# A change to a kernel

A Trainium2 kernel in raw Bass. Each change is traced through the code before it is run; then its result is given, and at the end why.

## The inputs

From the reference program:

~~~python
D_MODEL = 1024
BATCH = 1
SEQ = 128
DEPTH = 2
DEC_BATCH = 1
DEC_SEQ = 256
PAST_LEN = 128
F32 = jnp.float32
GRID_W = 64
N_HEADS = 8
N_KV_HEADS = 2
GQA_GROUP = N_HEADS // N_KV_HEADS
HEAD_DIM = 128
ATTN_W = N_HEADS * HEAD_DIM
KV_W = N_KV_HEADS * HEAD_DIM
WINDOW = 128
Q_BLOCK = 128
BAND = Q_BLOCK + 2 * WINDOW
ROPE_BASE = 10000.0
ROPE_PAIRS_PER_AXIS = HEAD_DIM // 4
D_RNN = 1024
LRU_BLOCKS = 16
LRU_BW = D_RNN // LRU_BLOCKS
LRU_C = 8.0
CONV_W = 4
CONV_LEFT = 2
N_EXPERTS = 16
N_GROUPS = 4
EXPERTS_PER_GROUP = N_EXPERTS // N_GROUPS
TOP_K = 2
D_EXPERT = 512
N_ADA = 6
EPS = 1e-6
IN_SPLITS = [ATTN_W, ATTN_W + KV_W, ATTN_W + 2 * KV_W, ATTN_W + 2 * KV_W + D_RNN,
             ATTN_W + 2 * KV_W + 2 * D_RNN, ATTN_W + 2 * KV_W + 2 * D_RNN + D_MODEL]
IN_COLS = ATTN_W + 2 * KV_W + 2 * D_RNN + 2 * D_MODEL
kernel_name = "hybrid_dit_prefix_swa_rglru_moe_step"
~~~

The reference program's inputs, by name, type and shape:

~~~text
x_prompt: float32 [1, 128, 1024]
x_sample: float32 [1, 256, 1024]
cache_k: float32 [1, 2, 128, 2, 128]
cache_v: float32 [1, 2, 128, 2, 128]
state_h: float32 [1, 2, 2, 1024]
c: float32 [1, 1024]
c_ctx: float32 [1024]
norm1_g: float32 [2, 1024]
norm2_g: float32 [2, 1024]
w_ada: float32 [2, 1024, 6144]
b_ada: float32 [2, 6144]
w_in: float32 [2, 1024, 5632]
conv_w: float32 [2, 4, 1024]
conv_b: float32 [2, 1024]
lru_wa: float32 [2, 2, 16, 64, 64]
lru_ba: float32 [2, 2, 1024]
lru_wx: float32 [2, 2, 16, 64, 64]
lru_bx: float32 [2, 2, 1024]
lru_lambda: float32 [2, 2, 1024]
attn_sink: float32 [2, 8]
w_attn_proj: float32 [2, 1024, 1024]
w_rnn_proj: float32 [2, 1024, 1024]
w_out: float32 [2, 1024, 1024]
router_w: float32 [1024, 16]
router_b: float32 [16]
w_gate_up: float32 [2, 16, 1024, 1024]
w_down: float32 [2, 16, 512, 1024]
final_norm_g: float32 [1024]
~~~

## The kernel

This version passes the check below. Parts that the changes do not touch are left out, as marked.

~~~python
import math
from contextlib import ExitStack
import numpy as np
import concourse.bass as bass
from concourse import mybir
F32 = mybir.dt.float32
F32R = mybir.dt.float32r
U32 = mybir.dt.uint32
I32 = mybir.dt.int32
ALU = mybir.AluOpType
ACT = mybir.ActivationFunctionType
AX = mybir.AxisListType
P = 128
D = 1024
KT = D // P
DEPTH = 2
CTX, LAT = 128, 256
T = CTX + LAT
TT = T // P
HEADS, KVH, HD = 8, 2, 128
GRP = HEADS // KVH
SCALE = HD ** -0.5
# ... lines 23 to 26 left out
EPS = 1e-6
# ... lines 28 to 30 left out
MORE = (2 * T - 1) // CAP
BLOCKS = NE + MORE
SEG = 3
CW = CTX + SEG + LAT
XW = CW + 3
LAT0 = CTX + SEG
# ... lines 37 to 71 left out
        else:
            s = min(range(SLOTS), key=lambda i: max(last[2 * i], last[2 * i + 1]))
            out.append((s, slot_uses[s], sorted({last[2 * s], last[2 * s + 1]})))
            slot_uses[s] += 1
            last[2 * s] = last[2 * s + 1] = n
    return out
CHUNK_SLOT = chunk_slots()
SPLIT = [(kind, n) for kind in ("q", "xr", "gr", "ap", "rp", "wo") for n in range(KT)]
SPLIT_AT = {t: n for n, t in enumerate(SPLIT)}
# ... lines 81 to 86 stand in the diff
ADA_SUM_AFTER = {("rp", 0): (0, 10), ("rp", 4): (0, 11), ("wo", 0): (1, 0), ("wo", 4): (1, 1)}
def gemm_order():
    o = [(0, "ada", c) for c in ADA_START]
    for l in range(DEPTH):
        o += [(l, "k", 0), (l, "k", 1), (l, "kvc", 0), (l, "vl", 0), (l, "vl", 1)]
        for h in range(HEADS):
            o += [(l, "q", h), (l, "krot", h) if h < 2 else (l, "qrot", h - 2)]
            if h % 4 == 3:
                o.append((l, "ada", 4 + h // 4))
# ... lines 96 to 133 left out
G_AT = {g: n for n, g in enumerate(gemm_order())}
T_AT = {g: n for n, g in enumerate(tran_order())}
def build(nc, x_prompt, x_sample, cache_k, cache_v, state_h, c, c_ctx, norm1_g, norm2_g, w_ada, b_ada,
# ... lines 137 to 140 left out
    with ctx:
# ... lines 142 to 145 left out
        def sb_r(name):
            base, shape = sb_at[name]
            return nc.alloc_sbuf_tensor_at(name + "_r", shape, F32R, offset=-(-base // 32) * 32)
        sems = {}
        def S(name):
            if name not in sems:
                sems[name] = ctx.enter_context(nc.semaphore(name))
            return sems[name]
        ring = sb("ring", [P, SLOTS, KT * CHUNK])
        xT = sb("xT", [P, KT, T])
        hT = sb("hT", [P, KT, T])
        parts = sb("parts", [P, 2, KT, T])
        qT = sb("qT", [P, HEADS, T])
        kT = sb("kT", [P, KVH, T])
# ... lines 160 to 166 left out
        gr = sb("gr", [P, KT, T])
        ga = sb("ga", [P, KT, T])
        gb = sb("gb", [P, KT, T])
# ... lines 170 to 172 left out
        before = con[:, 1024:1152]
# ... lines 174 to 181 left out
        ones = sb("ones", [P, P])
# ... lines 183 to 186 left out
        modT = sb("modT", [P, 48, 2])
        modA = sb("modA", [P, 4, KT, 2])
# ... lines 189 to 194 left out
        rs = hyb[:, 0:T]
# ... lines 196 to 199 left out
        gelu_t = tmp[:, 4:6, 0:T]
# ... lines 201 to 211 left out
        lpart = tmp[:, 3, 0:T]
# ... lines 213 to 227 left out
        hTf, xcf, gaf_r, gbf_r, spare_r = flat_r("hT"), flat_r("xc"), flat_r("ga"), flat_r("gb"), sb_r("spare")
# ... lines 229 to 235 left out
        def place(name, after, past=0, dt=F32):
            base = -(-sb_at[after][0] // 32) * 32 + past
            return nc.alloc_sbuf_tensor_at(name, [P, PIECE], dt, offset=base)[:, :]
# ... lines 239 to 241 left out
        high_homes = [("parts", 2 * PIECE * 4), ("xc", 0), ("xc", PIECE * 4), ("hT", 0)]
# ... lines 243 to 251 left out
        all_banks = ctx.enter_context(nc.psum_tensor("bank", [P, 8, 512], F32))
        banks = [all_banks[:, i, :] for i in range(8)]
        TB_pair, SB_pair = all_banks[:, 3:5, :], all_banks[:, 5:7, :]
        G, TB, SB, OB = banks[0:3], banks[3:5], banks[5:7], banks[7]
        out_banks = SB + G
        h2d = nc.dram_tensor("h2_rows", (T, D), F32, kind="Internal").ap()
        yd = nc.dram_tensor("expert_rows", (BLOCKS * CAP, D), F32, kind="Internal").ap()
        def g_ready(eng, g):
            eng.wait_ge(S("gemm_done"), G_AT[g] + 1)
            return G[G_AT[g] % 3]
        def g_free(g):
            return S(f"gbank_read{G_AT[g] % 3}")
        def g_read(eng, g):
            eng.wait_ge(g_free(g), G_AT[g] // 3 + 1)
        def t_ready(eng, g):
            eng.wait_ge(S("tran_done"), T_AT[g] + 1)
            return TB[T_AT[g] % 2]
        def t_free(g):
# ... lines 270 to 275 stand in the diff
            at = SPLIT_AT[kind, n]
            return w_parts[at // EARLY][at % EARLY % PAIRS_OF_PARTS]
        def released(n):
            l, name = CHUNKS[n]
            if CHUNKS[n] in PIECE_AT:
                return S("piece_used"), PIECE_AT[CHUNKS[n]] + 1
            if name.startswith("ada"):
                g = (l, "ada", int(name[3:]))
            elif name == "kv":
# ... lines 285 to 317 left out
        STREAM = [slice(0, CTX), slice(CTX, T)]
        block = ctx.enter_context(nc.Block())
        @block.sync
        def _(sy):
# ... lines 322 to 326 left out
            for t in range(TT):
                src = x_prompt[0] if t == 0 else x_sample[0, (t - 1) * P:t * P, :]
                sy.dma_start(xs[:, t, :], src).then_inc(S(f"x_loaded{t}"), 16)
# ... lines 330 to 368 left out
        def _(pe):
# ... lines 370 to 384 left out
            def product(g, slot, n, rhs, width=T, ready=None):
                bank = g_take(g)
                for k in range(KT):
                    if ready:
                        ready(k)
                    mm = pe.matmul(bank[:, 0:width], slot_kn(slot)[:, k, n * P:(n + 1) * P], rhs(k),
                                   start=(k == 0), stop=(k == KT - 1))
                mm.then_inc(S("gemm_done"), 1)
            def split_product(l, kind, n, high, low):
# ... lines 394 to 396 left out
                for k in range(KT):
                    for i, (w, x) in enumerate(((w_high, high), (w_high, low), (w_low, high))):
                        mm = pe.matmul(bank[:, 0:T], w[:, k, :], x[:, k, :],
# ... lines 400 to 404 left out
                for k in range(KT):
                    g = 32 * (k % 4)
                    mm = pe.matmul(bank[g:g + 32, :], cpad[:, k, :], slot_kn(s)[:, k, :],
                                   start=(k < 4), stop=(k >= 4), tile_position=(0, g))
                mm.then_inc(S("gemm_done"), 1)
            def mod_sum(l, cc):
                g_read(pe, (l, "ada", cc))
                bank = t_take((l, "mod", cc))
                for j in range(4):
                    mm = pe.matmul(bank[:, 2 * j:2 * j + 2], adap[:, cc % 2, j * P:(j + 1) * P], sumsel,
                                   start=(j == 0), stop=(j == 3), skip_group_check=True)
                mm.then_inc(S("tran_done"), 1)
            def square_sum(src, k, cols, count):
                pe.wait_ge(S("sq_ready"), count)
                return pe.matmul(OB[:, cols], ones[:, :], src[:, k, cols], start=(k == 0), stop=(k == KT - 1),
                                 skip_group_check=True)
            def square_sum_tile(base, t):
# ... lines 422 to 431 stand in the diff
            def x_turned_in(t):
                pe.wait_ge(S(f"x_loaded{t}"), 16)
                for i in range(2):
                    n = t * 2 + i
                    if n >= 2:
                        pe.wait_ge(S("x_taken"), n - 1)
                    for k in range(4):
                        kk = i * 4 + k
                        mm = pe.transpose(SB[i][:, k * P:(k + 1) * P], xs[:, t, kk * P:(kk + 1) * P], ident)
# ... lines 441 to 444 left out
            square_sum_tile(0, 0)
            x_turned_in(2)
            modulation(0, 0)
            square_sum_tile(0, 1)
            square_sum_tile(0, 2).then_inc(S("ss_done"), 1)
# ... lines 450 to 459 left out
            for l in range(1, DEPTH):
                vectors_turned(l)
            pe.wait_ge(S("cache_loaded"), DEPTH * 32)
            for l in range(DEPTH):
                bank = t_take((l, "kc", 0))
                for g in range(KVH):
                    mm = pe.transpose(bank[:, g * P:(g + 1) * P], kcache[:, l, g * P:(g + 1) * P], ident)
                mm.then_inc(S("tran_done"), 1)
            for l in range(DEPTH):
# ... lines 469 to 480 stand in the diff
                mm.then_inc(S("gemm_done"), 1)
                for t in range(2):
                    bank = g_take((l, "vl", t))
                    for k in range(KT):
                        mm = pe.matmul(bank[:, 0:256], hT[:, k, (t + 1) * P:(t + 2) * P],
                                       slot_kn(s)[:, k, 256:512], start=(k == 0), stop=(k == KT - 1))
                    mm.then_inc(S("gemm_done"), 1)
                def rotated(kind, i):
                    bank = g_take((l, kind, i))
                    src = kT if kind == "krot" else qT
                    g_read(pe, (l, kind[0], i))
                    pe.matmul(bank[:, 0:LAT], rotm, src[:, i, CTX:T], start=True, stop=True).then_inc(S("gemm_done"), 1)
# ... lines 493 to 511 left out
                def scores(u):
# ... lines 513 to 517 left out
                    if b == 0:
                        pe.matmul(SB[u % 2][:, 0:P], qT[:, h, 0:P], kT[:, g, 0:P], start=True, stop=True)\
# ... lines 520 to 522 left out
                    pe.matmul(SB[u % 2][:, 0:LAT], q, kT[:, g, CTX:T], start=True, stop=True, skip_group_check=True)
                    pe.matmul(SB[u % 2][:, LAT:LATK], q, kcT[:, l, g, :], start=True, stop=True,
# ... lines 525 to 532 left out
                def attend(u):
# ... lines 534 to 541 left out
                    for i, v in enumerate(vals):
                        mm = pe.matmul(OB[:, 0:P], v, pt[:, u % 2, i * P:(i + 1) * P],
# ... lines 544 to 546 left out
                for i in range(3 * KT):
# ... lines 548 to 553 left out
                    else:
                        product((l, kind, i % KT), s, i % 4, h_all)
# ... lines 556 to 560 left out
                    if i >= KT:
# ... lines 562 to 565 left out
                        for which, name in ((0, "gate_a"), (1, "gate_x")):
                            bank = g_take((l, name, n))
                            pe.matmul(bank[:, 0:CW], gatew[:, which, n % 2, :], xc[:, j, :],
# ... lines 569 to 573 left out
                for name, high, low in (("ap", parts_r[:, 0], parts_r[:, 1]), ("rp", qT_r, gr_r),
                                        ("wo", parts_r[:, 0], parts_r[:, 1])):
                    for n in range(KT):
# ... lines 577 to 581 left out
                        if n and name == "wo":
                            square_sum(gr, n - 1, slice(0, T), sq_base + n)
                        for plan, do in ((ADA_SUM_AFTER, mod_sum), (ADA_AFTER, modulation)):
                            if (name, n) in plan and plan[name, n][0] + l < DEPTH:
                                do(l + plan[name, n][0], plan[name, n][1])
                square_sum(gr, KT - 1, slice(0, T), sq_base + KT).then_inc(S("ss_done"), 1)
                if l + 1 < DEPTH:
                    modulation(l + 1, 2)
                    modulation(l + 1, 3)
                    mod_sum(l + 1, 2)
# ... lines 592 to 599 stand in the diff
                mm.then_inc(S("gemm_done"), 1)
                def h2_rows(i):
                    bank = t_take((l, "h2", i))
                    for k in range(4):
                        mm = pe.transpose(bank[:, k * P:(k + 1) * P], hT[:, i % 2 * 4 + k, i // 2 * P:(i // 2 + 1) * P], ident)
                    mm.then_inc(S("tran_done"), 1)
                h2_rows(0)
                h2_rows(1)
                bank = t_take((l, "logit", 0))
# ... lines 609 to 620 left out
                for t in range(TT + 1):
                    for i in range(min(t + 1, TT)):
                        lhs = before if i == t else ones[:, :]
# ... lines 624 to 638 left out
                def gate_up(slots, xt, done):
# ... lines 640 to 645 left out
                    mm.then_inc(done, 1)
                def down(slot, at, done):
                    for n in range(2):
                        for k in range(4):
                            mm = pe.matmul(SB[n][0:CAP, :], at[:, k, 0:CAP], slot_wide(slot)[:, k, n * 512:(n + 1) * 512],
                                           start=(k == 0), stop=(k == 3))
                    mm.then_inc(done, 1)
                def split_piece(name, out, high, low, q, pieces):
# ... lines 654 to 656 left out
                    for n in range(2):
                        cols = slice(n * 512, (n + 1) * 512)
                        for k in range(2):
                            for i, (x, w) in enumerate(((high, w_high), (low, w_high), (high, w_low))):
                                mm = pe.matmul(out[n], x[:, 2 * q + k, :], w[:, k, cols],
# ... lines 662 to 673 left out
                def gu(e):
                    n = l * NE + e
                    pe.wait_ge(S("xgT_low"), n + 1)
                    if e == 0:
                        done = G_AT[(l, "logits", 0)]
                        for b in range(2):
                            pe.wait_ge(S(f"gbank_read{b}"), len(range(b, done + 1, 3)))
                    for q in range(4):
                        split_piece(f"gu{e}", G, by_k(xgT_high, KT), by_k(xgT_low, KT), q, 4)
                def dn(e):
# ... lines 684 to 687 left out
                    for q in range(2):
                        split_piece(f"dn{e}", SB, by_k(actT_high, 4), by_k(actT_low, 4), q, 2)
                def aturn(e):
                    n = l * NE + e
                    pe.wait_ge(S("act_ready"), n + 1)
                    for k in range(4):
                        mm = pe.transpose(OB[:, k * CAP:(k + 1) * CAP], act[0:CAP, k * P:(k + 1) * P], ident[0:CAP, 0:CAP])
# ... lines 695 to 706 left out
                for b in range(MORE):
                    with pe.If(more > b):
# ... lines 709 to 715 left out
                        for k in range(4):
                            mm = pe.transpose(OB[:, k * CAP:(k + 1) * CAP], act[0:CAP, k * P:(k + 1) * P],
# ... lines 718 to 723 left out
                def combined(t):
                    pe.wait_ge(S("diag_ready"), l + 1)
                    pe.wait_ge(S(f"back{t}"), 32 * (l + 1))
                    for i in range(2):
                        g = (l, "comb", t * 2 + i)
                        if t == 0:
                            pe.wait_ge(S("xgT_low"), (l + 1) * NE)
                            bank = TB[T_AT[g] % 2]
                        else:
                            bank = t_take(g)
                        for k in range(4):
                            kk = i * 4 + k
                            for pick in range(2):
                                mm = pe.matmul(bank[:, k * P:(k + 1) * P], yg[t][pick][:, kk * P:(kk + 1) * P],
                                               diag[:, pick * TT + t, :], start=(pick == 0), stop=(pick == 1),
# ... lines 739 to 747 stand in the diff
                    pe.wait_ge(S("sq_ready"), sq_base + KT + t + 1)
                    if t:
                        pe.wait_ge(S("final_rms"), t)
                    for k in range(KT):
                        mm = pe.matmul(OB[:, t:t + 1], hT[:, k, cols], ones[:, 0:1], start=(k == 0), stop=(k == KT - 1),
                                       skip_group_check=True)
                    mm.then_inc(S("final_ss"), 1)
                    pe.wait_ge(S("xg_ready"), t + 1)
                    for i in range(2):
# ... lines 757 to 759 left out
                        for k in range(4):
                            mm = pe.transpose(out_banks[n % len(out_banks)][:, k * P:(k + 1) * P],
                                              xc[:, i * 4 + k, cols], ident)
                        mm.then_inc(S("y_out_turned"), 1)
                for t in range(TT + 1):
                    if t < TT:
                        combined(t)
# ... lines 767 to 769 left out
        def _(ac):
            chain = [0]
            def link(ins):
                chain[0] += 1
                ins.then_inc(S("act_chain"), 1)
                ac.wait_ge(S("act_chain"), chain[0])
            def small_loads(l):
# ... lines 777 to 785 left out
                for which, r0, n, src in rows:
                    ac.dma_start(vrow[r0:r0 + n, l, which, :], src).then_inc(S(f"vec_loaded{l}"), 16)
# ... lines 788 to 790 left out
            ac.activation(cvec[:, :], OB[:, 0:24], ACT.Copy).then_inc(S("cvec_ready"), 1)
            ac.activation(tmp[:, 6, 0:16], OB[:, 0:16], ACT.Tanh, scale=0.5).then_inc(S("cond_tanh"), 1)
            for l in range(DEPTH):
                small_loads(l)
            ac.dma_start(rb[:, :], router_b.rearrange("(a n) -> a n", a=1).broadcast_to([P, NE])).then_inc(S("router_loaded"), 16)
            ac.wait_ge(S("zeroed"), 1)
            ac.dma_start(rw[:, :, 0:NE], router_w.rearrange("(k p) n -> p k n", p=P)).then_inc(S("router_loaded"), 16)
            ac.dma_start(sinkb[:, :, :].rearrange("p l h -> p (l h)"),
                         attn_sink.rearrange("(a l) h -> a (l h)", a=1).broadcast_to([P, DEPTH * HEADS])).then_inc(S("router_loaded"), 16)
# ... lines 800 to 806 left out
            def rms(n):
                ac.wait_ge(S("ss_done"), n + 1)
                ac.activation(rs, OB[:, 0:T], ACT.Sqrt, bias=EPS, scale=1.0 / D).then_inc(S("rms_ready"), 1)
            ada_copy(0, 0)
            rms(0)
# ... lines 812 to 814 left out
            ac.activation(sp[:, 1, :, :], sp[:, 0, :, :], ACT.Exp, scale=-1.0).then_inc(S("lam_exp"), 1)
            for l in range(DEPTH):
# ... lines 817 to 829 left out
                    ac.activation(w_part(kind, n)[0], slot_kn(s)[:, :, n % 4 * P:(n % 4 + 1) * P], ACT.Copy)\
                        .then_inc(S("w_high"), 1)
                def modulated(which):
                    base = (2 * l + which) * KT
                    for k in range(KT):
                        if which == 0 and k % 4 == 0:
                            ac.wait_ge(S("first_mods"), 2 * l + k // 4 + 1)
                        ac.wait_ge(S("xn_ready"), base + k + 1)
                        ac.activation(hT[:, k, CTX:T], hT[:, k, CTX:T], ACT.Identity,
# ... lines 839 to 845 stand in the diff
                def copy_out(g, dst, width):
                    bank = g_ready(ac, g)
                    ac.activation(dst, bank[:, 0:width], ACT.Copy).then_inc(g_free(g), 1)
                for g in range(KVH):
                    copy_out((l, "k", g), kT[:, g, :], T)
                if l:
                    ac.wait_ge(S("cache_stored"), l * 32)
                copy_out((l, "kvc", 0), kvc[:, :], 512)
                for t in range(2):
                    copy_out((l, "vl", t), vl[:, t, :], 256)
                for h in range(HEADS):
                    high_part(h + AHEAD)
                    copy_out((l, "q", h), qT[:, h, :], T)
# ... lines 859 to 864 left out
                for j in range(KT):
# ... lines 866 to 872 left out
                    ac.activation(xp[:, 2:2 + CTX], bank[:, 0:CTX], ACT.Copy)
                    ac.activation(xp[:, 2 + LAT0:2 + CW], bank[:, CTX:T], ACT.Copy).then_inc(g_free((l, "xr", j)), 1)
                    if j % 4 == 3:
                        ada_copy(l, 6 + j // 4)
                def exps(u):
# ... lines 878 to 884 left out
                    ac.activation(pr[:, u % 2, 0:w], SB[u % 2][:, 0:w], ACT.Exp, bias=smx[:, u % 2, 1:2],
                                  scale=SCALE, accum_out=smx[:, u % 2, 2:3])
                    ac.activation(smx[:, u % 2, 3:4], sinkb[:, l, h:h + 1], ACT.Exp, bias=smx[:, u % 2, 1:2])\
# ... lines 888 to 896 left out
                def att_copy(u):
                    h, b = UNITS[u]
                    ac.wait_ge(S("att_done"), l * len(UNITS) + u + 1)
                    ac.activation(qT[:, h, b * P:(b + 1) * P], OB[:, 0:P], ACT.Copy).then_inc(S("att_copied"), 1)
                def lru_tables(n):
# ... lines 902 to 911 left out
                    ac.activation(a, bank[:, 0:CW], ACT.Tanh, bias=hb[:, 0, l, cb:cb + 1], scale=0.5)\
                        .then_inc(g_free((l, "gate_a", n)), 1)
                    bank = g_ready(ac, (l, "gate_x", n))
                    ac.activation(ti, bank[:, 0:CW], ACT.Tanh, bias=hb[:, 1, l, cb:cb + 1], scale=0.5)\
                        .then_inc(g_free((l, "gate_x", n)), 1)
                    g_read(ac, (l, "gate_a", n))
                    ac.activation(th, a, ACT.Tanh, bias=c_log[1], scale=c_log[1])
                    link(ac.activation(a, a, ACT.Exp, bias=c_log[0], scale=c_log[0]))
# ... lines 920 to 922 left out
                def lru_root(n):
                    ac.wait_ge(S("lru_square"), l * 16 + n + 1)
                    th = tmp[:, 2 + n % 2, :]
                    ac.activation(th, th, ACT.Sqrt, scale=0.25).then_inc(S("root_ready"), 1)
                def gelu_tanh(j):
                    ac.wait_ge(S("gelu_arg"), l * KT + j + 1)
                    ac.activation(gelu_t[:, j % 2, :], gelu_t[:, j % 2, :], ACT.Tanh, scale=GELU_C)\
                        .then_inc(S("gelu_tanh"), 1)
                for i in range(3 * KT):
# ... lines 932 to 940 left out
                    if kind == "gr":
                        copy_out((l, kind, j), gr[:, j, :], T)
# ... lines 943 to 948 left out
                    else:
# ... lines 950 to 952 left out
                        ac.activation(dst[:, j, :], bank[:, 0:T], ACT.Tanh, scale=0.5).then_inc(g_free(g), 1)
# ... lines 954 to 970 left out
                rms(2 * l + 1)
# ... lines 972 to 976 left out
                ac.activation(lpart, bank[:, 0:T], ACT.Copy).then_inc(g_free((l, "logits", 0)), 1)
                g_read(ac, (l, "logits", 0))
                ac.nop().then_inc(S("logits_copied"), 1)
                for t in range(TT):
# ... lines 981 to 985 left out
                    if t == 0:
                        bank = t_ready(ac, (l, "logit", 0))
                        ac.activation(rt[:, 0, :, :].rearrange("p t e -> p (t e)"), bank[:, 0:TT * NE], ACT.Exp, scale=-1.0)\
# ... lines 989 to 1009 left out
                def tanh_g(e):
# ... lines 1011 to 1014 left out
                    ac.activation(silu_t[0:CAP, :], G[0][0:CAP, :], ACT.Tanh, scale=0.5).then_inc(S("silu_tanh"), 1)
                def copy_act(e):
                    n = l * NE + e
                    ac.wait_ge(S("act_turned"), n + 1)
                    ac.activation(actT_high, OB[:, :], ACT.Copy).then_inc(S("actT_high"), 1)
# ... lines 1020 to 1063 left out
                for b in range(MORE):
                    with ac.If(more > b):
# ... lines 1066 to 1071 left out
                        ac.activation(silu_t[0:CAP, :], G[0][0:CAP, :], ACT.Tanh, scale=0.5).then_inc(S(f"x_act{l}"), 1)
                        ac.wait_ge(S(f"x_pe{l}"), b * 4 + 3)
                        ac.activation(actT[:, :, 0:CAP], OB[:, 0:4 * CAP].rearrange("p (k c) -> p k c", k=4),
                                      ACT.Copy).then_inc(S(f"x_act{l}"), 1)
                        ac.wait_ge(S(f"x_pe{l}"), b * 4 + 4)
                        if b:
                            ac.wait_ge(S(f"x_stored{l}"), 16 * b)
                        ac.activation(yo[0][0:CAP, 0:512], SB[0][0:CAP, :], ACT.Copy).then_inc(S(f"x_act{l}"), 1)
                        ac.activation(yo[0][0:CAP, 512:1024], SB[1][0:CAP, :], ACT.Copy).then_inc(S(f"x_y_ready{l}"), 1)
                    with ac.Else():
                        ac.nop()
                def squares_of_tile(t):
                    for i in range(2):
                        t_read(ac, (l, "comb", t * 2 + i))
# ... lines 1086 to 1093 stand in the diff
                    ac.activation(rms_c[:, 0, t:t + 1], OB[:, t:t + 1], ACT.Sqrt, bias=EPS, scale=1.0 / D)\
                        .then_inc(S("final_rms"), 1)
                    ac.wait_ge(S("y_out_turned"), 2 * t + 1)
                    ac.wait_ge(S("final_rstd"), t + 1)
                    n = 2 * t
                    ac.activation(y_rows[:, n * 512:(n + 1) * 512], out_banks[n % len(out_banks)][:, :], ACT.Copy,
                                  scale=rms_c[:, 1, t:t + 1]).then_inc(S("y_out_a"), 1)
                    ac.wait_ge(S("y_out_a"), t + 1)
                    dst = y_prompt[0] if t == 0 else y_sample[0, (t - 1) * P:t * P, :]
                    ac.dma_start(dst[:, 0:512], y_rows[:, n * 512:(n + 1) * 512]).then_inc(S("y_out_stored"), 16)
                for t in range(TT + 1):
                    if t < TT:
                        squares_of_tile(t)
# ... lines 1107 to 1112 left out
        def _(ve):
            chain = [0]
            def link(ins):
                chain[0] += 1
                ins.then_inc(S("dve_chain"), 1)
                ve.wait_ge(S("dve_chain"), chain[0])
                return ins
            ve.memset(ones[:, :], 1.0)
# ... lines 1121 to 1130 left out
            def squares_of_tile(t):
                cols = slice(t * P, (t + 1) * P)
                ve.tensor_tensor(hT[:, :, cols], xT[:, :, cols], xT[:, :, cols], ALU.mult).then_inc(S("sq_ready"), 1)
            for t in range(TT):
                for i in range(2):
                    ve.wait_ge(S("x_tran"), t * 2 + i + 1)
                    ve.tensor_copy(xT[:, i * 4:i * 4 + 4, t * P:(t + 1) * P],
                                   SB[i][:, :].rearrange("p (k c) -> p k c", k=4)).then_inc(S("x_taken"), 1)
                ve.wait_ge(S("x_taken"), 2 * t + 2)
                squares_of_tile(t)
# ... lines 1141 to 1156 left out
            def softplus():
                ve.wait_ge(S("lam_exp"), 1)
                link(ve.tensor_scalar(sp_(2), sp_(1), 2.0, None, ALU.add))
                link(ve.reciprocal(sp_(4), sp_(2)))
# ... lines 1161 to 1174 left out
            def mod_add(l, cc):
# ... lines 1176 to 1178 left out
                ve.tensor_tensor(modT[:, cc * 4:cc * 4 + 4, 0], pair[:, :, 0], b, ALU.add)
                ve.tensor_tensor(modT[:, cc * 4:cc * 4 + 4, 1], pair[:, :, 1], b, ALU.add)\
                    .then_inc(t_free((l, "mod", cc)), 1)
                kk = 4 * (cc % 2)
                m = modT[:, cc * 4:cc * 4 + 4, :]
                if cc // 2 in (1, 4):
                    t_read(ve, (l, "mod", cc))
                    g0 = 88 if cc // 2 == 1 else 96
                    g = vec[:, l, 0, g0 + kk:g0 + kk + 4]
                    for st in range(2):
                        link(ve.scalar_tensor_tensor(modA[:, cc // 8, kk:kk + 4, st], m[:, :, st], 1.0, g, ALU.add, ALU.mult))
                elif cc // 2 == 2:
                    t_read(ve, (l, "mod", cc))
                    link(ve.tensor_scalar(modA[:, 2, kk:kk + 4, :], m, 0.5, None, ALU.mult))
                elif cc // 2 == 5:
# ... lines 1194 to 1218 stand in the diff
                    cached_keys()
                    softplus()
                def halves(high, low, src):
                    link(ve.tensor_copy(high, src))
                    return ve.tensor_tensor(low, src, high.bitcast(F32), ALU.subtract)
                def low_part(at):
                    kind, n = SPLIT[at]
                    s, use, _ = CHUNK_SLOT[CHUNK_AT[(l, f"{kind}{n // 4}")]]
                    if l == 0 and at == 2:
                        ve.wait_ge(S("rows_zero"), 16 * MORE)
                    ve.wait_ge(S("w_high"), split_no(l, kind, n) + 1)
                    high, low = w_part(kind, n)
# ... lines 1231 to 1238 stand in the diff
                    low_part(at)
                def rope(kind, i):
                    bank = g_ready(ve, (l, kind, i))
                    x = (kT if kind == "krot" else qT)[:, i, CTX:T]
                    turned = tmp[:, 6, 0:LAT]
                    ve.tensor_tensor(turned, bank[:, 0:LAT], sinT, ALU.mult).then_inc(g_free((l, kind, i)), 1)
                    link(ve.tensor_tensor(x, x, cosT, ALU.mult))
                    g_read(ve, (l, kind, i))
                    link(ve.tensor_tensor(x, x, turned, ALU.add))
# ... lines 1248 to 1272 left out
                def softmax_max(u):
# ... lines 1274 to 1277 left out
                    if b:
                        cols = slice(P, LAT) if b == 1 else slice(0, P)
                        link(ve.tensor_tensor(SB[u % 2][:, cols], SB[u % 2][:, cols], mask[b - 1], ALU.add))
                    link(ve.tensor_reduce(smx[:, u % 2, 0:1], SB[u % 2][:, 0:w], AX.X, ALU.max))
                    ve.tensor_scalar(smx[:, u % 2, 1:2], smx[:, u % 2, 0:1], -SCALE, nsink[:, l, h:h + 1], ALU.mult, ALU.min)\
                        .then_inc(S("max_ready"), 1)
                def softmax_norm(u):
# ... lines 1285 to 1288 left out
                    link(ve.reciprocal(smx[:, u % 2, 5:6], smx[:, u % 2, 4:5]))
# ... lines 1290 to 1295 left out
                def scan(n):
# ... lines 1297 to 1303 left out
                    for st in range(2):
                        cs = slice(0, CTX) if st == 0 else slice(LAT0, CW)
# ... lines 1306 to 1311 left out
                    last = dst[:, CTX - 1:CTX] if d == 0 else dst[:, 0:1]
# ... lines 1313 to 1315 left out
                    if d == 1:
                        for st in range(2):
                            cs = slice(0, CTX) if st == 0 else slice(LAT0, CW)
                            ins = ve.tensor_tensor(th[:, cs], hyb[:, cs], ti[:, cs], ALU.add)
                        link(ins)
                        for st in range(2):
                            cs = slice(0, CTX) if st == 0 else slice(LAT0, CW)
# ... lines 1323 to 1364 left out
                for n in range(KT):
# ... lines 1366 to 1368 left out
                    ve.scalar_tensor_tensor(ga[:, n, :], ga[:, n, :], 1.0, bank[:, 0:T], ALU.add, ALU.mult)\
                        .then_inc(g_free((l, "ap", n)), 1)
                for n in range(KT):
# ... lines 1372 to 1374 left out
                    ve.scalar_tensor_tensor(gb[:, n, :], gb[:, n, :], 1.0, bank[:, 0:T], ALU.add, ALU.mult)\
# ... lines 1376 to 1381 left out
                for n in range(KT):
                    if n + AHEAD < KT:
                        low_part(EARLY + 2 * KT + n + AHEAD)
                    bank = g_ready(ve, (l, "wo", n))
                    for st in range(2):
                        ins = ve.scalar_tensor_tensor(xT[:, n, STREAM[st]], bank[:, STREAM[st]], modA[:, 2, n, st:st + 1],
                                                      xT[:, n, STREAM[st]], ALU.mult, ALU.add)
                    ins.then_inc(g_free((l, "wo", n)), 1)
                    g_read(ve, (l, "wo", n))
# ... lines 1391 to 1397 stand in the diff
                    ve.nop().then_inc(S("first_mods"), 2)
                t_read(ve, (l, "logit", 0))
                R = lambda i: rt[:, i, :, :]
                bc_e = lambda v: v.rearrange("p (a e) -> p a e", a=1).broadcast_to([P, TT, NE])
                link(ve.tensor_scalar(R(0), R(0), 1.0, None, ALU.add))
                link(ve.reciprocal(R(1), R(0)))
                link(ve.tensor_tensor(R(2), R(1), bc_e(rb[:, :]), ALU.add))
                quad = rt[:, 2, :, :].rearrange("p t (g i) -> p (t g) i", i=EG)
                q4 = lambda i: rt4[:, i, :]
# ... lines 1407 to 1418 left out
                bc1 = lambda v, w: v.rearrange("p (t a) -> p t a", a=1).broadcast_to([P, TT, w])
                bg = iota_g.rearrange("p (a g) -> p a g", a=1).broadcast_to([P, TT, NG])
# ... lines 1421 to 1425 left out
                in_grp = rt4[:, 6, :].rearrange("p (g a) -> p g a", a=1).broadcast_to([P, TT * NG, EG])
# ... lines 1427 to 1429 left out
                off = rt4[:, 7, :].rearrange("p (g a) -> p g a", a=1).broadcast_to([P, TT * NG, EG])
# ... lines 1431 to 1445 left out
                both = lambda v: v.rearrange("p (a t) e -> p a t e", a=1).broadcast_to([P, 2, TT, NE])
                both_e = lambda v: v.rearrange("p (a b e) -> p a b e", a=1, b=1).broadcast_to([P, 2, TT, NE])
# ... lines 1448 to 1450 left out
                link(ve.reciprocal(r1(3), r1(2)))
                ve.tensor_tensor(gates[:, :, :], p2(1), r1(3).rearrange("p (a t) -> p a t", a=1).broadcast_to([P, 2, TT]), ALU.mult)
# ... lines 1453 to 1462 left out
                for k in range(2, T // CAP):
# ... lines 1464 to 1467 left out
                link(ve.tensor_tensor_scan(e_upto, ones[:, 0:NE], e_more, 0.0, ALU.mult, ALU.add))
                over_ = first
                for k in range(2, T // CAP):
# ... lines 1471 to 1519 left out
                def act_low(e):
                    ve.wait_ge(S("actT_high"), l * NE + e + 1)
                    ve.tensor_tensor(actT_low, OB[:, :], actT_high.bitcast(F32), ALU.subtract).then_inc(S("actT_low"), 1)
# ... lines 1523 to 1560 left out
                        ve.nop()
                def x_update(t):
                    st = 0 if t == 0 else 1
                    for i in range(2):
                        g = (l, "comb", t * 2 + i)
                        bank = t_ready(ve, g)
                        for k in range(4):
                            kk = i * 4 + k
                            x = xT[:, kk, t * P:(t + 1) * P]
                            ins = ve.scalar_tensor_tensor(x, bank[:, k * P:(k + 1) * P], modA[:, 3, kk, st:st + 1], x,
# ... lines 1571 to 1578 stand in the diff
                    ve.reciprocal(rms_c[:, 1, t:t + 1], rms_c[:, 0, t:t + 1]).then_inc(S("final_rstd"), 1)
                    ve.wait_ge(S("final_rstd"), t + 1)
                    ve.wait_ge(S("y_out_turned"), 2 * t + 2)
                    n = 2 * t + 1
                    ve.tensor_scalar(y_rows[:, n * 512:(n + 1) * 512], out_banks[n % len(out_banks)][:, :],
                                     rms_c[:, 1, t:t + 1], None, ALU.mult).then_inc(S("y_out_b"), 1)
                gain = cvec[:, 16:24].rearrange("p (k a) -> p k a", a=1).broadcast_to([P, KT, P])
                for t in range(TT + 1):
                    if t < TT:
                        x_update(t)
                        for i in range(2):
                            t_read(ve, (l, "comb", 2 * t + i))
                        cols = slice(t * P, (t + 1) * P)
                        ve.tensor_tensor(xc[:, :, cols], xT[:, :, cols], gain, ALU.mult).then_inc(S("xg_ready"), 1)
                    if t:
                        final_half(t - 1)
        @block.gpsimd
        def _(po):
            po.memset(gatew[:, :, :, :], 0.0).then_inc(S("gatew_zero"), 1)
            po.wait_ge(S("gatew_zero"), 1)
            po.wait_ge(S("zeroed"), 1)
            s, use, _ = CHUNK_SLOT[CHUNK_AT[(0, f"ada{ADA_START[-1]}")]]
            po.wait_ge(S(f"w_loaded{s}"), 16 * (use + 1))
            for b in range(MORE):
                row = (NE + b) * CAP
# ... lines 1604 to 1614 stand in the diff
                for n, (d, j) in enumerate(PAIRS):
                    m = l * 16 + n
                    if m >= 2:
                        q = m - 2
                        po.wait_ge(S("gemm_done"), G_AT[(q // 16, "gate_x", q % 16)] + 1)
                    for which, w in enumerate((lru_wa, lru_wx)):
                        for half in range(2):
                            po.dma_start(gatew[half * 64:half * 64 + 64, which, n % 2, half * 64:half * 64 + 64],
                                         w[l, d, 2 * j + half]).then_inc(S(f"gatew_loaded{n % 2}"), 16)
                modulated(1)
                t_read(po, (l, "ids", 0))
                po.wait_ge(S("h2_stored"), (l + 1) * TT * 16)
                def gather(dst, idx, sem):
                    po.indirect_dma_start(out=dst, out_offset=None, in_=h2d[:, :],
                                          in_offset=bass.IndirectOffsetOnAxis(ap=idx, axis=0)).then_inc(sem, 16)
                for e in range(NE):
                    n = l * NE + e
                    if e >= 2:
                        po.wait_ge(S("x_turned"), n - 1)
                    gather(xg[e % 2][0:CAP, :], ids[0:CAP, e:e + 1], S(f"row_gathered{e % 2}"))
                po.wait_ge(S("blocks_known"), l + 1)
                more = po.value_load(nri[0:1, 0:1], min_val=0, max_val=MORE)
                for b in range(MORE):
                    with po.If(more > b):
                        po.wait_ge(S("experts_done"), l + 1)
                        if b:
                            po.wait_ge(S(f"x_pe{l}"), 4 * b)
                        gather(xg[0][0:CAP, :], ids[0:CAP, NE + b:NE + b + 1], S(f"x_gathered{l}"))
                    with po.Else():
                        po.nop()
                po.wait_ge(S("experts_done"), l + 1)
                po.wait_ge(S("blocks_over"), l + 1)
                po.wait_ge(S("rows_zero"), 16 * MORE)
                po.wait_ge(S("places_known"), l + 1)
                for t in range(TT):
                    for pick in range(2):
                        po.indirect_dma_start(out=yg[t][pick], out_offset=None, in_=yd[:, :],
# ... lines 1652 to 1656 left out
_OUTS = [(1, CTX, D), (1, LAT, D), (1, DEPTH, CTX, KVH, HD), (1, DEPTH, CTX, KVH, HD), (1, DEPTH, 2, D)]
def shape_constants():
# ... lines 1659 to 1667 left out
    ang = np.concatenate([ang, ang], 1).T.astype(np.float32)
# ... lines 1669 to 1671 left out
    before = (i < j).astype(np.float32)
# ... lines 1673 to 1677 left out
    tok = np.arange(T).reshape(TT, P).T
# ... lines 1679 to 1698 left out
~~~

## The check

Each version is built for the chip and then run in the instruction-level simulator with its race detector on. The run must end, and the outputs must be finite and agree with the reference within bounds. A version can fail by a data race, a semaphore race, a deadlock, NaN or inf, wrong values, a read of memory that it has not written, or a refusal by the build. The simulator fills memory that was never written with NaN and refuses most reads of bytes that still belong to an earlier tile. The race detector takes semaphore waits and drains, with what follows from them, as order. Queue order serves between TensorE's matmuls and transposes, except in the row-tile case below; on another engine it does not order a compute instruction's write after an earlier compute instruction's read, whatever the distance. It also counts as data races, when nothing orders them, two engines on one PSUM bank and 32-partition quadrant, reads included; two matmuls from different row tiles of one tiling mode into one bank and quadrant; and two Pool instructions in which different Q7 cores both read or both write the same 16 partitions, the cores being counted from each operand's start partition. A wait on an engine's compute instruction covers its earlier compute instructions. Most reads of SBUF or PSUM bytes last written under another tensor's name are refused, padding included.

## Change 1, to the kernel above

~~~diff
--- before.py
+++ after.py
@@ -81,6 +81,7 @@
 EARLY = 3 * KT
 AHEAD = 2
 PAIRS_OF_PARTS = 3
+REST = 2
 UNITS = [(h, b) for h in range(HEADS) for b in range(3)]
 PAIRS = [(d, j) for j in range(KT) for d in range(2)]
 ADA_AFTER = {("ap", 7): (0, 10), ("rp", 3): (0, 11), ("rp", 7): (1, 0), ("wo", 3): (1, 1)}
@@ -270,6 +271,13 @@
             return S(f"tbank_read{T_AT[g] % 2}")
         def t_read(eng, g):
             eng.wait_ge(t_free(g), T_AT[g] // 2 + 1)
+        def h_ready(eng, l, which, k):
+            n = 2 * l + which
+            eng.wait_ge(S("h_ready_a"), n * KT + k + 1)
+            if k < KT - REST:
+                eng.wait_ge(S("h_ready_p"), n * (KT - REST) + k + 1)
+            else:
+                eng.wait_ge(S("h_ready_d"), n * REST + k - (KT - REST) + 1)
         def split_no(l, kind, n):
             return l * len(SPLIT) + SPLIT_AT[kind, n]
         def w_part(kind, n):
@@ -422,10 +430,6 @@
                 for k in range(KT):
                     mm = square_sum(hT, k, slice(t * P, (t + 1) * P), base + t + 1)
                 return mm
-            def square_sum_tiles(base, done):
-                for t in range(TT):
-                    mm = square_sum_tile(base, t)
-                mm.then_inc(done, 1)
             pe.wait_ge(S("const_loaded"), 64)
             pe.transpose(OB[:, 0:24], crow[:, :], ident[0:24, 0:24]).then_inc(S("cond_tran"), 1)
             xs = grf[:, 0:3072].rearrange("p (t n) -> p t n", t=TT)
@@ -469,12 +473,9 @@
                 sq_base = TT + l * (KT + TT)
                 def h_all(k):
                     return hT[:, k, :]
-                def h_ready(k):
-                    pe.wait_ge(S("h_ready_p"), 2 * l * KT + k + 1)
-                    pe.wait_ge(S("h_ready_a"), 2 * l * KT + k + 1)
                 s = weights(l, "kv")
                 for g in range(KVH):
-                    product((l, "k", g), s, g, h_all, ready=None if g else h_ready)
+                    product((l, "k", g), s, g, h_all, ready=None if g else lambda k: h_ready(pe, l, 0, k))
                 bank = g_take((l, "kvc", 0))
                 for k in range(KT):
                     mm = pe.matmul(bank[:, :], hT[:, k, 0:P], slot_kn(s)[:, k, :], start=(k == 0), stop=(k == KT - 1))
@@ -592,8 +593,7 @@
                     mod_sum(l + 1, 3)
                 bank = g_take((l, "logits", 0))
                 for k in range(KT):
-                    pe.wait_ge(S("h_ready_p"), (2 * l + 1) * KT + k + 1)
-                    pe.wait_ge(S("h_ready_a"), (2 * l + 1) * KT + k + 1)
+                    h_ready(pe, l, 1, k)
                     g = 32 * (k % 4)
                     mm = pe.matmul(bank[g:g + 32, 0:T], rw[:, k, :], hT[:, k, :],
                                    start=(k < 4), stop=(k >= 4), tile_position=(0, g))
@@ -739,9 +739,12 @@
                                                skip_group_check=True)
                         mm.then_inc(S("tran_done"), 1)
                 if l + 1 < DEPTH:
-                    for t in range(TT):
-                        combined(t)
-                    square_sum_tiles(sq_base + KT, S("ss_done"))
+                    combined(0)
+                    combined(1)
+                    square_sum_tile(sq_base + KT, 0).then_inc(S("ss_context"), 1)
+                    combined(2)
+                    square_sum_tile(sq_base + KT, 1)
+                    square_sum_tile(sq_base + KT, 2).then_inc(S("ss_done"), 1)
                     continue
                 def final_rows(t):
                     cols = slice(t * P, (t + 1) * P)
@@ -839,7 +842,8 @@
                                       bias=modT[:, which * 24 + k, 1:2], scale=modA[:, which, k, 1:2])\
                             .then_inc(S("h_ready_a"), 1)
                 if l:
-                    rms(2 * l)
+                    ac.wait_ge(S("ss_done"), 2 * l + 1)
+                    ac.activation(rs[:, CTX:T], OB[:, CTX:T], ACT.Sqrt, bias=EPS, scale=1.0 / D).then_inc(S("rms_ready"), 1)
                 modulated(0)
                 for at in range(AHEAD):
                     high_part(at)
@@ -1086,8 +1090,11 @@
                     cols = slice(t * P, (t + 1) * P)
                     ac.activation(hT[:, :, cols], xT[:, :, cols], ACT.Square).then_inc(S("sq_ready"), 1)
                 if l + 1 < DEPTH:
-                    for t in range(TT):
-                        squares_of_tile(t)
+                    squares_of_tile(0)
+                    squares_of_tile(1)
+                    ac.wait_ge(S("ss_context"), l + 1)
+                    ac.activation(rs[:, 0:CTX], OB[:, 0:CTX], ACT.Sqrt, bias=EPS, scale=1.0 / D).then_inc(S("rms_ready"), 1)
+                    squares_of_tile(2)
                     continue
                 def final_half(t):
                     ac.wait_ge(S("final_ss"), t + 1)
@@ -1194,25 +1201,42 @@
                     t_read(ve, (l, "mod", cc))
                     link(ve.tensor_copy(modA[:, 3, kk:kk + 4, :], m))
             norms = [0]
-            def rstd():
+            def rms_wait():
                 norms[0] += 1
                 ve.wait_ge(S("rms_ready"), norms[0])
-                link(ve.reciprocal(rs, rs))
+            def normed_context():
+                cols = slice(0, CTX)
+                link(ve.reciprocal(rs[:, cols], rs[:, cols]))
+                r = rs[:, cols].rearrange("p (k t) -> p k t", k=1).broadcast_to([P, KT, CTX])
+                ve.tensor_tensor(hT[:, :, cols], xT[:, :, cols], r, ALU.mult).then_inc(S("xn_context"), 1)
+            def normed_latent():
+                cols = slice(CTX, T)
+                link(ve.reciprocal(rs[:, cols], rs[:, cols]))
+                for k in range(KT):
+                    ve.tensor_tensor(hT[:, k, cols], xT[:, k, cols], rs[:, cols], ALU.mult).then_inc(S("xn_ready"), 1)
             for l in range(DEPTH):
-                def normed():
-                    rstd()
-                    for k in range(KT):
-                        ve.tensor_tensor(hT[:, k, :], xT[:, k, :], rs, ALU.mult).then_inc(S("xn_ready"), 1)
+                def context_rest(which):
+                    ve.wait_ge(S("xn_context"), 2 * l + which + 1)
+                    for k in range(KT - REST, KT):
+                        ve.tensor_scalar(hT[:, k, 0:CTX], hT[:, k, 0:CTX], modA[:, which, k, 0:1],
+                                         modT[:, which * 24 + k, 0:1], ALU.mult, ALU.add).then_inc(S("h_ready_d"), 1)
                 if l == 0:
                     small_vectors(0)
                     mod_add(0, 0)
-                normed()
+                    rms_wait()
+                    normed_context()
+                else:
+                    rms_wait()
+                normed_latent()
                 if l == 0:
                     mod_add(0, 2)
                     ve.nop().then_inc(S("first_mods"), 1)
                     mod_add(0, 1)
                     mod_add(0, 3)
                     ve.nop().then_inc(S("first_mods"), 1)
+                ve.wait_ge(S("first_mods"), 2 * l + 2)
+                context_rest(0)
+                if l == 0:
                     for n in range(1, DEPTH):
                         small_vectors(n)
                     lambda_abs()
@@ -1231,8 +1255,8 @@
                     ve.tensor_tensor(low, slot_kn(s)[:, :, n % 4 * P:(n % 4 + 1) * P], high.bitcast(F32), ALU.subtract)\
                         .then_inc(S("w_low"), 1)
                 for i in range(2):
-                    ve.wait_ge(S("h_ready_p"), 2 * l * KT + 4 * i + 4)
-                    ve.wait_ge(S("h_ready_a"), 2 * l * KT + 4 * i + 4)
+                    for k in range(4 * i, 4 * i + 4):
+                        h_ready(ve, l, 0, k)
                     ks = slice(4 * i, 4 * i + 4)
                     halves(parts_r[:, 0, ks, :], parts_r[:, 1, ks, :], hT[:, ks, :]).then_inc(S("h_split"), 1)
                 for at in range(AHEAD):
@@ -1391,7 +1415,10 @@
                     ve.tensor_tensor(gr[:, n, :], xT[:, n, :], xT[:, n, :], ALU.mult).then_inc(S("sq_ready"), 1)
                     if n in (1, 5) and l + 1 < DEPTH:
                         mod_add(l + 1, n // 4)
-                normed()
+                rms_wait()
+                normed_context()
+                normed_latent()
+                context_rest(1)
                 if l + 1 < DEPTH:
                     mod_add(l + 1, 2)
                     mod_add(l + 1, 3)
@@ -1571,8 +1598,11 @@
                                                           ALU.mult, ALU.add)
                         ins.then_inc(t_free(g), 1)
                 if l + 1 < DEPTH:
-                    for t in range(TT):
-                        x_update(t)
+                    x_update(0)
+                    x_update(1)
+                    rms_wait()
+                    normed_context()
+                    x_update(2)
                     continue
                 def final_half(t):
                     ve.wait_ge(S("final_rms"), t + 1)
@@ -1604,11 +1634,10 @@
                 po.dma_start(yd[row:row + CAP, :], zrow[0:CAP, :]).then_inc(S("rows_zero"), 16)
             for l in range(DEPTH):
                 def modulated(which):
-                    base = (2 * l + which) * KT
-                    for k in range(KT):
+                    po.wait_ge(S("xn_context"), 2 * l + which + 1)
+                    for k in range(KT - REST):
                         if which == 0 and k % 4 == 0:
                             po.wait_ge(S("first_mods"), 2 * l + k // 4 + 1)
-                        po.wait_ge(S("xn_ready"), base + k + 1)
                         po.tensor_scalar(hT[:, k, 0:CTX], hT[:, k, 0:CTX], modA[:, which, k, 0:1],
                                          modT[:, which * 24 + k, 0:1], ALU.mult, ALU.add).then_inc(S("h_ready_p"), 1)
                 modulated(0)
~~~

### Trace

1. The hunks, in order.
- `REST = 2` is new.
- `h_ready(eng, l, which, k)` waits on `h_ready_a`, then on `h_ready_p` (k<6) or `h_ready_d` (k 6,7).
- `square_sum_tiles` goes. The K products, the logits and the DVE split use the new `h_ready`.
- PE layer end: combined(0), combined(1), square sum of tile 0 (`ss_context`), combined(2), square sums of tiles 1 and 2 (`ss_done`). All square sums write `OB`.
- ACT: `rms(2*l)` for l=1 becomes a Sqrt over the latent columns of `OB`. At the layer end a Sqrt over `OB[:, 0:CTX]` goes between squares 1 and 2.
- DVE: `normed` splits into `normed_context` (`xn_context`) and `normed_latent` (`xn_ready`), with `context_rest` writing hT k=6,7. At the layer end the context norm runs between x_update(1) and x_update(2).
- Pool: `modulated` waits on `xn_context` and runs k=0..5.

2. Do the `h_ready` counts match? The index n=2l+which runs 0..3. ACT increments 8 per n, Pool 6, DVE 2. For n=3, k=7 the waits are `h_ready_a` 32 and `h_ready_d` 3*2+7-6+1=8. For n=1, k=5 the Pool wait is 12. Totals are 32, 24 and 8, so every wait is reachable and exact.

3. `rms_ready` and `norms`: ACT increments at rms(0), rms(1), layer-0 end context, layer-1 latent, rms(3), which makes five. DVE's `rms_wait` occurs at layer-0 start, layer-0 middle, layer-0 end, layer-1 start and layer-1 middle, also five and in that order. `ss_done` is 1 at the start, 2 after wo, 3 at the layer-0 end, 4 after layer-1 wo; ACT's latent wait is 2*1+1=3, and rms(3) waits for 4. These agree.

4. `xn_context` is incremented at layer-0 start, layer-0 middle, layer-0 end (for layer 1) and layer-1 middle. Pool's wait 2l+which+1 gives 1, 2, 3, 4. `xn_ready` stays at 8 per norm, so ACT's `base + k + 1` still holds.

5. Does DVE deadlock on `ve.wait_ge(S("first_mods"), 2 * l + 2)`? At l=0 its own two nops come first, giving 2. At l=1 `ve.nop().then_inc(S("first_mods"), 2)` in layer 0 gave 4. Both increments are earlier on the same queue. The Pool wait for k=0 and k=4 asks 1,2 and then 3,4, as before.

6. Operands of `context_rest`: hT, `modA` and `modT` in SBUF, two per-partition scalars of one dtype, legal for VectorE. The same-engine read after write needs a semaphore, by the Trainium skill's VectorE page: the `xn_context` wait supplies it for hT, and the `modA`/`modT` writes are covered by the `link` waits in `mod_add`.

7. Layer-end `normed_context` reads xT columns 0..127, which x_update(0) wrote on DVE. The chain is: x_update's `t_free` increment, ACT squares 0 after `t_read`, `sq_ready`, PE, `ss_context`, ACT Sqrt, `rms_ready`, DVE. It then overwrites hT columns 0..127, last read by PE's tile-0 square sum, which `ss_context` covers. ACT's squares 2 write columns 256..383. These are ordered.

8. Bank `OB` at the layer-0 end. ACT's printed order is squares 0, squares 1, `ac.wait_ge(S("ss_context"), l + 1)`, Sqrt reading `OB[:, 0:CTX]`, squares 2. PE's is tile-0 square sum incrementing `ss_context`, `combined(2)`, then `square_sum_tile(sq_base + KT, 1)` writing `OB[:, 128:256]` on all 128 partitions. Does anything hold that second write until the Sqrt has read?

9. Numbers for l=0: sq_base=3, base=11. The tile-1 matmuls wait `sq_ready` >= base+1+1 = 13. Squares 0 brings 12 and squares 1 brings 13, both issued on ACT before the Sqrt. So this wait can pass before the Sqrt starts; it is no order for it.

10. Could `combined(2)` supply the order? Its waits: `diag_ready` (set before), `back2` (Pool gathers issued after the experts), and `t_take` for comb 4 and comb 5. The body of `t_take` is not printed, but by `t_read`/`t_free` a TB bank is released by the reader two transfers earlier, which for consecutive comb entries means comb 2 and comb 3, read by x_update(1). On DVE x_update(1) stands before `rms_wait()`, so it does not follow the Sqrt either. Only `x_update(2)` follows `rms_wait`, and that reads comb 4 and 5, which PE does not await before tile 1. The tran order is left out, yet a release dependent on the Sqrt would have to come from x_update(2), which consumes these very banks.

11. So PE writes bank `OB`, quadrants 0..3, while ACT may read the same bank and quadrants at other columns. The Trainium skill's PSUM page states that two engines on one bank and quadrant collide even at disjoint columns, so columns 0..127 against 128..255 is no escape. The old code read `OB` only after `ss_done`, when all tiles were summed. The final-layer loop has a wait of exactly this kind, `if t: pe.wait_ge(S("final_rms"), t)`; the new sequence has none.

12. Tile 2's square sum waits for `sq_ready` 14, from squares 2, which ACT issues after the Sqrt; a wait on ACT's instruction covers the earlier Sqrt. Only tile 1 is exposed. The `start=True` of tile 1 clears bits, not the tile-0 data, so values alone would survive.

13. The later latent Sqrt waits `ss_done` 3, after tile 2, and covers columns CTX:T. PE's next `OB` write lies beyond the K and V products, which need `h_ready_a`, which follows that Sqrt. This place is ordered.

14. Weighing: counts, operands and hT traffic hold. The unordered pair is PE's tile-1 square sum against ACT's context Sqrt on bank `OB`, at the end of layer 0, present on every schedule as far as ordering goes. The forecast is a data race by PSUM bank conflict.

Verdict before the run: it fails with a data race (chance of passing: 6 in 100).

### Result

The version failed with a data race.

~~~text
PsumBankConflict: PSUM bank conflict (core 0): PE WRITE(bank) and the earlier Activation READ(bank) both use PSUM bank 7, partitions 0-31, and nothing orders them: the earlier instruction is Activation instruction #565 and engine PE is only synchronized with Activation instructions through #564.
Prior Instruction I-10578 : ACT Activation wait:S[ss_context]>=1 out=[dt.float32@hyb_set:[[387, 128], [1, 128]]] in=[dt.float32@bank_set+3584:[[4096, 128], [1, 128]], 0.000001, 0.0009765625, 0] func=ActivationFunctionType.Sqrt  update:S[rms_ready]++1
Current Instruction I-5128 :  PE Matmult wait:S[sq_ready]>=13 out=[dt.float32@bank_set+3712:[[4096, 128], [1, 128]]] in=[dt.float32@hT_set+128:[[3072, 128], [1, 128]], dt.float32@ones_set:[[128, 128], [1, 128]]] start_tensor_calc=True stop_tensor_calc=False tile_size=(128, 128) tile_position=(0, 0) 
~~~

## Trying a fix

Steps 8 to 11 found this. The message's bank 7 is `OB`: Matmult I-5128, `sq_ready` >= 13, is tile 1's sum; Activation #565 is the context Sqrt. PE must await `rms_ready` 3, or `3 * l + 3`, before tile 1; later `OB` writes are already ordered.

~~~diff
--- before.py
+++ after.py
@@ -744,4 +744,5 @@
                     square_sum_tile(sq_base + KT, 0).then_inc(S("ss_context"), 1)
                     combined(2)
+                    pe.wait_ge(S("rms_ready"), 3 * l + 3)
                     square_sum_tile(sq_base + KT, 1)
                     square_sum_tile(sq_base + KT, 2).then_inc(S("ss_done"), 1)
~~~

`rms_ready` reaches 3 only with the context Sqrt, after rms(0) and rms(1), so tile 1 follows the read of bank 7. No cycle arises: the Sqrt needs `ss_context`, already issued by PE, and squares 0 and 1, which need combined(0) and combined(1). The fourth increment needs `ss_done` from after the wait. The risk left is a later fault in the early write of `rs` or the split norm, hidden so far; none shows in the printed lines. Chance of passing: 87 in 100.

The patched version passed the check.

The run confirms that `pe.wait_ge(S("rms_ready"), 3 * l + 3)` orders the tile-1 sum after the context Sqrt, and no later fault shows; the patched version was not run on a chip. This cures the fault. It gives up only the overlap of that Sqrt with the tile-1 sum: `combined(2)` still stands before the wait, and the early context norm stays.

## Why change 1 failed

The deciding rule is the Trainium skill's PSUM page: two engines may not touch one bank and quadrant together, even at disjoint columns. Before the change this norm's Sqrt read `OB` only after `ss_done`, which followed the last tile's sum.

On a chip the run can go wrong when the two overlap: that page measured TensorE writes against ScalarE reads giving `PSUM_COLLISION` and wrong read data. This kernel on a chip: not run.

The trace in hindsight. Steps 8 to 11 decided it. The recounts hold: base 11, waits 13 and 14, five `rms_ready` increments, `ss_done` 3 and 4. Step 10 rested on the unprinted body of `t_take` and the unprinted order of transfers; the message settles it, since it finds PE synchronized with ACT only up to the instruction before the Sqrt. Step 12's order for tile 2 is not tested alone by the patched version: its new wait stands before tile 1 and so orders tile 2 after the Sqrt as well. Its remark that the values alone would survive goes too far: it holds for the clearing of the bits, but a read that collides with the matmul's write can return wrong data.

To carry over. When a sum over several tiles in one PSUM bank is split so that another engine reads the first tile's columns early, check that the next tile's matmul waits for that read or uses another bank or another 32-partition quadrant; disjoint columns do not separate them.
